# A change to a kernel

A Trainium2 kernel in Tile for eight cores. Each change is traced through the code before it is run; then its result is given, and at the end why.

## The inputs

From the reference program:

~~~python
D_MODEL = 1024
BATCH = 1
SEQ = 2048
DEPTH = 1
D_SSM = D_MODEL
SSM_HEAD_DIM = 64
SSM_HEADS = D_SSM // SSM_HEAD_DIM
SSM_GROUPS = 2
SSM_STATE = 128
CONV_WIDTH = 5
CHUNK = 128
D_XBC = D_SSM + 2 * SSM_GROUPS * SSM_STATE
ATTN_HEAD_DIM = 64
ATTN_HEADS = D_MODEL // ATTN_HEAD_DIM
ATTN_KV_HEADS = 4
D_ATTN = ATTN_HEADS * ATTN_HEAD_DIM
D_KV = ATTN_KV_HEADS * ATTN_HEAD_DIM
WINDOW = 128
BLOCK = 128
D_MIX = D_SSM + D_ATTN
D_FF = 4 * D_MODEL
EPS = 1e-6
IN_SIZES = (D_SSM, D_XBC, 2 * SSM_HEADS, D_ATTN, D_KV, D_KV)
D_IN = sum(IN_SIZES)
IN_OFFSETS = tuple(int(o) for o in np.cumsum(IN_SIZES)[:-1])
kernel_name = "hybrid_ssd_swa_encoder_layer"
_drawn_inputs = setup_float32
def setup_float32(seed: int = 0) -> dict:
    key = jax.random.key(0)
    ks = jax.random.split(key, 18)
    f32 = jnp.float32
    nrm = lambda k, shape, scale: jax.random.normal(k, shape, f32) * scale
    gain = lambda k, shape: 1.0 + 0.05 * jax.random.normal(k, shape, f32)
    dt0 = jnp.exp(jax.random.uniform(ks[5], (DEPTH, 2, SSM_HEADS), f32,
                                     jnp.log(1e-3), jnp.log(1e-1)))
    dt_bias = dt0 + jnp.log(-jnp.expm1(-dt0))
    a_log = jnp.log(jax.random.uniform(ks[6], (DEPTH, 2, SSM_HEADS), f32, 1.0, 16.0))
    return {
        "x": nrm(ks[0], (BATCH, SEQ, D_MODEL), 1.0),
        "norm_mix_pre": gain(ks[1], (DEPTH, D_MODEL)),
        "w_in": nrm(ks[2], (DEPTH, D_MODEL, D_IN), D_MODEL ** -0.5),
        "conv_w": nrm(ks[3], (DEPTH, CONV_WIDTH, D_XBC), CONV_WIDTH ** -0.5),
        "conv_b": nrm(ks[4], (DEPTH, D_XBC), 0.01),
        "dt_bias": dt_bias,
        "a_log": a_log,
        "d_skip": gain(ks[7], (DEPTH, SSM_HEADS)),
        "ssm_norm": gain(ks[8], (DEPTH, D_SSM)),
        "attn_sink": nrm(ks[9], (DEPTH, ATTN_HEADS), 0.5),
        "w_out": nrm(ks[10], (DEPTH, D_MIX, D_MODEL), D_MIX ** -0.5),
        "norm_mix_post": gain(ks[11], (DEPTH, D_MODEL)),
        "norm_mlp_pre": gain(ks[12], (DEPTH, D_MODEL)),
        "w_up": nrm(ks[13], (DEPTH, D_MODEL, D_FF), D_MODEL ** -0.5),
        "w_down": nrm(ks[14], (DEPTH, D_FF, D_MODEL), D_FF ** -0.5),
        "norm_mlp_post": gain(ks[15], (DEPTH, D_MODEL)),
    }
def setup_float32(seed=0):
    import zlib
    import numpy as np
    out = dict(_drawn_inputs(seed))
    spreads = {}
    factors = {'conv_b': 4.877, 'd_skip': 3.48, 'attn_sink': 8.0}
    for name, (base, spread) in spreads.items():
        noise = np.random.default_rng([zlib.crc32(name.encode()), seed]).standard_normal(out[name].shape)
        drawn = base * np.exp(spread * noise) if base else spread * noise
        out[name] = __import__('jax').numpy.asarray(drawn.astype(out[name].dtype))
    for name, factor in factors.items():
        out[name] = (out[name] * factor).astype(out[name].dtype)
    return out
def setup_inputs():
    return {k: jnp.asarray(v).astype(jnp.bfloat16) for k, v in setup_float32(0).items()}
~~~

## The kernel

This version passes the check below.

~~~python
import numpy as np
import ml_dtypes
import concourse.bass as bass
import concourse.tile as tile
from concourse import mybir
from concourse.libnrt import PhysicalAddress, get_dma_mask_from_physical, logical_to_physical_core_id
AF = mybir.ActivationFunctionType
OP = mybir.AluOpType
BF = mybir.dt.bfloat16
FH = mybir.dt.float16
F32 = mybir.dt.float32
EPS = 1e-6
D = 1024
NH = 16
def input_shard_spec():
    return {}
def _consts():
    i = np.arange(128)
    le = (i[:, None] <= i[None, :]).astype(np.float64)
    ge = (i[:, None] >= i[None, :]).astype(np.float64)
    lt = (i[:, None] < i[None, :]).astype(np.float64)
    gt = (i[:, None] > i[None, :]).astype(np.float64)
    cb = np.eye(128).astype(ml_dtypes.bfloat16)
    ch = np.concatenate([gt, lt, le, ge, np.ones((128, 128))], 1).astype(np.float16)
    q = i[:, None]
    k = np.arange(384)[None, :]
    dist = np.abs(k - 128 - q)
    pc = np.zeros((8, 128, 2, 384), np.float32)
    fl = np.ones((8, 128, 20), np.float32)
    for r in range(8):
        for c in range(2):
            key = (2 * r + c) * 128 + k - 128
            ok = (dist <= 128) & (key >= 0) & (key < 2048)
            pc[r, :, c] = np.where(ok, -dist, -(2.0 ** 30))
    for h in range(NH):
        slope = 2.0 ** (-8.0 * (h + 1) / NH)
        fl[:, (h % 2) * 64:(h % 2) * 64 + 64, 4 + h // 2] = 0.125 / slope
    fl[:, :, 12:] = -0.5
    fl[0, :, 0] = 0.0
    fl[7, :, 3] = 0.0
    return cb, ch, pc.astype(ml_dtypes.bfloat16), fl
def kernel(tc, ins, outs):
    nc = tc.nc
    V, S, G, T = nc.vector, nc.scalar, nc.gpsimd, nc.tensor
    cbn, chn, pcn, fln = _consts()
    cb_d = nc.inline_tensor(cbn, "c_bf")
    ch_d = nc.inline_tensor(chn, "c_fh")
    pc_d = nc.inline_tensor(pcn, "c_dist")
    fl_d = nc.inline_tensor(fln, "c_flag")
    from contextlib import ExitStack
    st = ExitStack()
    wp = st.enter_context(tc.tile_pool(name="w", bufs=6))
    cp = st.enter_context(tc.tile_pool(name="const", bufs=1))
    ps = st.enter_context(tc.psum_pool(name="ps", bufs=8))
    NB = {"pj": 2, "s": 2, "pt": 2, "sd": 2}
    def psum(tag, shape, dt=F32, name="ps"):
        return ps.tile(shape, dt, name=name, tag=tag, bufs=NB[tag])
    def flat(ap):
        return ap.rearrange("p a b -> p (a b)")
    p_small = st.enter_context(tc.tile_pool(name="small", bufs=4))
    p1c = ExitStack()
    p1 = p1c.enter_context(tc.tile_pool(name="p1", bufs=1))
    p1r = p1c.enter_context(tc.tile_pool(name="p1r", bufs=2))
    wi, wo, wu, wd = ins["w_in"][0], ins["w_out"][0], ins["w_up"][0], ins["w_down"][0]
    def w_load(src, n, name, after=None):
        k = src.shape[0] // 128
        t = wp.tile([128, k, n], BF, name=name, tag="w")
        dm = nc.sync.dma_start(out=t[:], in_=src.rearrange("(c p) n -> p c n", p=128))
        if after is not None:
            tc.add_manual_dep(dm.ins, after.ins.name, mybir.DependencyInfo(mybir.DependencyClass.Sync, mybir.DependencyReason.DATA),
                              reason="weights behind the state exchange")
        return t
    hT = p1.tile([128, 8, 512], BF, name="hT")
    pid = nc.sync.partition_id()
    x = ins["x"]
    def k2tile(shape, name, dt=BF):
        return p1.tile(shape, dt, name=name, tag="k2", bufs=9)
    xt = [k2tile([128, D], f"x{j}") for j in range(4)]
    offs = [(pid * 256 + 1920) % 2048, pid * 256, pid * 256 + 128, (pid * 256 + 256) % 2048]
    vec = cp.tile([84, 128], BF, name="vec")
    nc.scalar.dma_start(out=vec[0:8, :], in_=ins["norm_mix_pre"][0].rearrange("(c p) -> c p", p=128))
    cb = cp.tile([128, 128], BF, name="cb")
    nc.scalar.dma_start(out=cb[:], in_=cb_d[:, :])
    nc.scalar.dma_start(out=vec[8:68, :], in_=ins["conv_w"][0].rearrange("t (c p) -> (t c) p", p=128))
    for j in (1, 2):
        nc.sync.dma_start(out=xt[j][:], in_=x[0, bass.ds(offs[j], 128), :])
    flag = cp.tile([128, 20], F32, name="flag")
    nc.sync.dma_start(out=flag[:], in_=fl_d[bass.ds(pid, 1)].rearrange("a p n -> p (a n)"))
    w_q = [w_load(wi[:, 2592:3104], 512, "w_q0")]
    for j in (0, 3):
        nc.sync.dma_start(out=xt[j][:], in_=x[0, bass.ds(offs[j], 128), :])
    w_dt = cp.tile([128, 8, 32], BF, name="w_dt")
    nc.sync.dma_start(out=w_dt[:], in_=wi[:, 2560:2592].rearrange("(c p) n -> p c n", p=128))
    w_bc = w_load(wi[:, 2048:2560], 512, "w_bc")
    ident = cb[:, 0:128]
    nhalf = flag[:, 12:20]
    nc.scalar.dma_start(out=vec[68:76, :], in_=ins["ssm_norm"][0].rearrange("(c p) -> c p", p=128))
    nc.scalar.dma_start(out=vec[76:84, :], in_=ins["norm_mlp_pre"][0].rearrange("(c p) -> c p", p=128))
    def bc_load(name, ap, n, dt=BF):
        t = cp.tile([128, n], dt, name=name)
        nc.sync.dma_start(out=t[:], in_=ap.partition_broadcast(128))
        return t
    dtb = bc_load("dtb", ins["dt_bias"][0].rearrange("a h -> (a h)"), 32)
    alg = bc_load("alg", ins["a_log"][0].rearrange("a h -> (a h)"), 32)
    ch = cp.tile([128, 640], FH, name="ch")
    nc.sync.dma_start(out=ch[:], in_=ch_d[:, :])
    gt_h, lt_h, le_h, ge_h, ones_h = (ch[:, 128 * i:128 * i + 128] for i in range(5))
    cbr = cp.tile([12, 128], BF, name="cbr")
    nc.sync.dma_start(out=cbr[:], in_=ins["conv_b"][0].rearrange("(c p) -> c p", p=128))
    dskb = cp.tile([128, 8], BF, name="dskb")
    for a in range(2):
        nc.sync.dma_start(out=dskb[64 * a:64 * a + 64, :], in_=ins["d_skip"][0].rearrange("(c a) -> a c", a=2)[a].partition_broadcast(64))
    w_q.append(w_load(wi[:, 3104:3616], 512, "w_q1"))
    w_kv = w_load(wi[:, 3616:4128], 512, "w_kv")
    dist = cp.tile([128, 2, 384], BF, name="dist")
    nc.sync.dma_start(out=dist[:], in_=pc_d[bass.ds(pid, 1)].rearrange("a p c n -> p (a c) n"))
    snk = bc_load("snk", ins["attn_sink"][0], NH)
    w_xs = [w_load(wi[:, 1024 + 512 * i:1536 + 512 * i], 512, f"w_xs{i}") for i in range(2)]
    w_z = [w_load(wi[:, 512 * i:512 * i + 512], 512, f"w_z{i}") for i in range(2)]
    w_o = [w_load(wo[512 * i:512 * i + 512, :], D, f"w_o{i}") for i in (2, 3, 0, 1)]
    vps = psum("sd", [128, 84], BF, "vps")
    T.transpose(vps[:], vec[:], ident[0:84, 0:84])
    vecT = cp.tile([128, 84], F32, name="vecT")
    V.tensor_copy(vecT[:], vps[:])
    nmix, nssm, nmlp = vecT[:, 0:8], vecT[:, 68:76], vecT[:, 76:84]
    cwh = cp.tile([128, 60], F32, name="cwh")
    V.tensor_scalar(cwh[:], vecT[:, 8:68], 0.5, None, op0=OP.mult)
    def rstd_of(ss, name, scale=1.0 / D, eps=EPS, n=1):
        v = p_small.tile([128, n], F32, name=name + "v", tag="rs_v")
        V.tensor_scalar(v[:], ss, scale, eps, op0=OP.mult, op1=OP.add)
        r = p_small.tile([128, n], F32, name=name + "r", tag="rs_r")
        G.tensor_tensor(r[:], v[:], nhalf[:, 0:n], op=OP.pow)
        return r
    hts = [k2tile([128, D], f"h{j}") for j in range(4)]
    for pair in ((1, 2), (0, 3)):
        for j in pair:
            ss = p_small.tile([128, 1], F32, name=f"ss{j}", tag="ss")
            junk = p1r.tile([128, D], BF, name=f"junk{j}", tag="r2", bufs=3)
            if j in (1, 0):
                S.activation(junk[:], xt[j][:], AF.Square, accum_out=ss[:])
            else:
                V.scalar_tensor_tensor(junk[:], xt[j][:], 1.0, xt[j][:], op0=OP.mult, op1=OP.mult, accum_out=ss[:])
            r = rstd_of(ss[:], f"rx{j}")
            if j in (0, 3):
                V.tensor_scalar(hts[j][:], xt[j][:], r[:], flag[:, j:j + 1], op0=OP.mult, op1=OP.mult)
            else:
                V.tensor_scalar(hts[j][:], xt[j][:], r[:], None, op0=OP.mult)
        for cc_ in range(2):
            tp_ = psum("s" if cc_ else "pt", [128, 4, 2, 128], BF, f"hps{pair[0]}{cc_}")
            for c4 in range(4):
                c = 4 * cc_ + c4
                for n, j in enumerate(pair):
                    T.transpose(tp_[:, c4, n, :], hts[j][:, 128 * c:128 * c + 128], ident)
                if pair[0] == 1:
                    dst, src = hT[:, c, 128:384], flat(tp_[:, c4])
                else:
                    dst, src = hT[:, c, :].rearrange("p (a b) -> p a b", b=128)[:, 0::3, :], tp_[:, c4]
                if c % 2 == 0:
                    V.tensor_scalar(dst, src, nmix[:, c:c + 1], None, op0=OP.mult)
                else:
                    S.activation(dst, src, AF.Copy, scale=nmix[:, c:c + 1])
    dps = psum("sd", [128, 2, 32], F32, "dps")
    for t in range(2):
        for c in range(8):
            T.matmul(dps[:, t, :], hT[:, c, 128 + 128 * t:256 + 128 * t], w_dt[:, c, :], start=c == 0, stop=c == 7)
    qT = p1.tile([128, 8, 256], BF, name="qT")
    def q_proj(i):
        pp = psum("pj", [128, 256], F32, f"qps{i}")
        for c in range(8):
            T.matmul(pp[:], w_q[i // 4][:, c, 128 * (i % 4):128 * (i % 4) + 128], hT[:, c, 128:384], start=c == 0, stop=c == 7)
        S.activation(qT[:, i, :], pp[:], AF.Copy, scale=flag[:, 4 + i:5 + i])
    for i in range(4):
        q_proj(i)
    u = p1.tile([128, 2, 32], F32, name="u")
    V.tensor_tensor(u[:], dps[:], dtb[:].unsqueeze(1).to_broadcast([128, 2, 32]), op=OP.add)
    au = p1.tile([128, 2, 32], F32, name="au")
    S.activation(au[:], u[:], AF.Abs)
    S.activation(au[:], au[:], AF.Exp, scale=-1.0)
    S.activation(au[:], au[:], AF.Ln, bias=1.0)
    dt = p1.tile([128, 2, 32], F32, name="dt")
    V.scalar_tensor_tensor(dt[:], u[:], 0.0, au[:], op0=OP.max, op1=OP.add)
    aexp = p1.tile([128, 32], F32, name="aexp")
    S.activation(aexp[:], alg[:], AF.Exp)
    dA0 = p1.tile([128, 2, 32], F32, name="dA0")
    V.scalar_tensor_tensor(dA0[:], dt[:], -1.0, aexp[:].unsqueeze(1).to_broadcast([128, 2, 32]), op0=OP.mult, op1=OP.mult)
    dA = p1.tile([128, 2, 32], FH, name="dA")
    V.tensor_scalar(dA[:], dA0[:], -60000.0, None, op0=OP.max)
    dAf = p1.tile([128, 2, 32], F32, name="dAf")
    V.tensor_copy(dAf[:], dA[:])
    nsnk = p1.tile([128, NH], F32, name="nsnk")
    V.tensor_scalar(nsnk[:], snk[:], -1.0, None, op0=OP.mult)
    dec = p1.tile([128, 2, 96], F32, name="dec")
    for c in range(2):
        eps_ = psum("sd", [128, 96], F32, f"eps{c}")
        T.matmul(eps_[:, 0:16], le_h, dA[:, c, 0:16], start=True, stop=True)
        T.matmul(eps_[:, 16:32], ge_h, dA[:, c, 16:32], start=True, stop=True)
        T.matmul(eps_[:, 32:48], gt_h, dA[:, c, 0:16], start=True, stop=True)
        T.matmul(eps_[:, 48:64], lt_h, dA[:, c, 16:32], start=True, stop=True)
        T.matmul(eps_[:, 64:96], ones_h, dA[:, c, :], start=True, stop=True)
        S.activation(dec[:, c, :], eps_[:], AF.Exp)
    wfb = p1.tile([128, 2, 32], F32, name="wfb")
    V.tensor_tensor(wfb[:], dec[:, :, 32:64], dt[:], op=OP.mult)
    mixT = cp.tile([128, 16, 256], BF, name="mixT")
    bcn = p1.tile([128, 4, 256], BF, name="bcn")
    xs = p1.tile([128, 8, 256], BF, name="xs")
    kT = p1.tile([128, 4, 512], BF, name="kT")
    vt = p1.tile([128, 4, 4, 65], BF, name="vt")
    def att_proj():
        for gp in range(2):
            pp = psum("pj", [128, 512], F32, f"kps{gp}")
            for c in range(8):
                T.matmul(pp[:], w_kv[:, c, 128 * gp:128 * gp + 128], hT[:, c, :], start=c == 0, stop=c == 7)
            V.tensor_copy(kT[0:64, 2 * gp, :], pp[0:64, :])
            V.tensor_copy(kT[64:128, 2 * gp + 1, :], pp[64:128, :])
            nc.scalar.dma_start(out=kT[64:128, 2 * gp, :], in_=kT[0:64, 2 * gp, :])
            nc.scalar.dma_start(out=kT[0:64, 2 * gp + 1, :], in_=kT[64:128, 2 * gp + 1, :])
        V.memset(vt[:, :, :, 64:65], 1.0)
        for j in range(4):
            pp = psum("pj", [128, 4, 64], F32, f"vps{j}")
            for c in range(8):
                T.matmul(flat(pp[:]), hT[:, c, 128 * j:128 * j + 128], w_kv[:, c, 256:512], start=c == 0, stop=c == 7)
            S.copy(vt[:, j, :, 0:64], pp[:])
        for i in range(4, 8):
            q_proj(i)
    class Att:
        def __init__(self, c, g):
            self.c, self.g = c, g
            self.sp = {}
        def score(self, j):
            c, g, h = self.c, self.g, 4 * self.g + j
            if j == 0:
                self.nm = p1r.tile([128, 4], F32, name=f"nm{c}{g}", tag="nm")
                self.P = p1r.tile([128, 4, 384], BF, name=f"P{c}{g}", tag="P", bufs=2)
            hs = slice(64 * (h % 2), 64 * (h % 2) + 64)
            self.sp[j] = psum("s", [128, 384], F32, f"sp{c}{h}")
            T.matmul(self.sp[j][:], qT[hs, h // 2, 128 * c:128 * c + 128], kT[hs, g, 128 * c:128 * c + 384], start=True, stop=True)
        def prob(self, j):
            c, g, h = self.c, self.g, 4 * self.g + j
            slope = 2.0 ** (-8.0 * (h + 1) / NH)
            sb = p1r.tile([128, 384], F32, name=f"sb{c}{h}", tag="sb", bufs=2)
            V.tensor_tensor_reduce(sb[:], self.sp[j][:], dist[:, c, :], -slope, nsnk[:, h:h + 1], OP.add, OP.min, self.nm[:, j:j + 1])
            S.activation(self.P[:, j, :], sb[:], AF.Exp, bias=self.nm[:, j:j + 1], scale=-1.0)
        def sink(self):
            c, g = self.c, self.g
            self.es = p1r.tile([128, 4], F32, name=f"es{c}{g}", tag="es")
            V.tensor_tensor(self.es[:], self.nm[:], snk[:, 4 * g:4 * g + 4], op=OP.add)
            S.activation(self.es[:], self.es[:], AF.Exp)
        def turn(self, jj, eng=None):
            c, g = self.c, self.g
            if jj == 0:
                self.PT = p1r.tile([128, 4, 3, 128], BF, name=f"PT{c}{g}", tag="PT", bufs=2)
            tp_ = psum("pt", [128, 2, 3, 128], BF, f"ptp{c}{g}{jj}")
            for j in range(2):
                for kb in range(3):
                    T.transpose(tp_[:, j, kb, :], self.P[:, 2 * jj + j, 128 * kb:128 * kb + 128], ident)
            o, i_ = self.PT[:, 2 * jj:2 * jj + 2].rearrange("p a b c -> p (a b c)"), tp_[:].rearrange("p a b c -> p (a b c)")
            if eng is None:
                eng = V if jj == 0 and g % 2 == 0 else S
            if eng is V:
                V.tensor_copy(o, i_)
            else:
                S.copy(o, i_)
        def av(self):
            c, g = self.c, self.g
            op_ = psum("pt", [128, 4, 65], F32, f"op{c}{g}")
            for j in range(4):
                for kb in range(3):
                    T.matmul(op_[:, j, :], self.PT[:, j, kb, :], vt[:, c + kb, g, :], start=kb == 0, stop=kb == 2)
            den = p1r.tile([128, 4], F32, name=f"den{c}{g}", tag="den")
            V.tensor_tensor(den[:], self.es[:], op_[:, :, 64], op=OP.add)
            V.reciprocal(den[:], den[:])
            self.ya = p1r.tile([128, 256], BF, name=f"ya{c}{g}", tag="ya")
            V.tensor_tensor(self.ya[:].rearrange("p (j d) -> p j d", j=4), op_[:, :, 0:64],
                            den[:].unsqueeze(2).to_broadcast([128, 4, 64]), op=OP.mult)
        def store(self):
            c, g = self.c, self.g
            yp = psum("pt", [128, 2, 128], BF, f"yap{c}{g}")
            for ct in range(2):
                T.transpose(yp[:, ct, :], self.ya[:, 128 * ct:128 * ct + 128], ident)
            S.copy(mixT[:, 8 + 2 * g:10 + 2 * g, 128 * c:128 * c + 128], yp[:])
    def attention(c, gs):
        for g in gs:
            at = Att(c, g)
            for j in range(4):
                at.score(j)
                at.prob(j)
            at.sink()
            at.turn(0)
            at.turn(1)
            at.av()
            at.store()
    diags = {}
    def diag_of(ct):
        dg = p1.tile([128, 5, 128], BF, name=f"diag{ct}", tag="diag", bufs=4)
        for tp in range(5):
            sc = cwh[:, tp * 12 + ct:tp * 12 + ct + 1]
            if tp == 4:
                S.activation(dg[:, tp, :], ident, AF.Copy, scale=sc)
            elif tp % 2 == 1:
                V.tensor_scalar(dg[:, tp, :], ident, sc, None, op0=OP.mult)
            else:
                G.tensor_scalar(dg[:, tp, :], ident, sc, 1.0, op0=OP.mult, op1=OP.mult)
        return dg
    def xbc(ct):
        if ct >= 8:
            w, o = w_bc, (ct - 8) * 128
        else:
            w, o = w_xs[ct // 4], (ct % 4) * 128
        dg = diag_of(ct)
        pp = psum("pj", [128, 260], F32, f"xbc{ct}")
        for c in range(8):
            T.matmul(pp[:], w[:, c, o:o + 128], hT[:, c, 126:386], start=c == 0, stop=c == 7)
        xb = p1r.tile([128, 260], BF, name=f"xb{ct}", tag="xb", bufs=3)
        if ct % 2 == 0:
            V.tensor_copy(xb[:], pp[:])
        else:
            S.copy(xb[:], pp[:])
        cps = psum("sd", [128, 256], F32, f"cps{ct}")
        for tp in range(5):
            T.matmul(cps[:], dg[:, tp, :], xb[:, tp:tp + 256], start=tp == 0, stop=False)
        T.matmul(cps[:], cbr[:], ident[0:12, ct:ct + 1].to_broadcast([12, 256]), start=False, stop=True)
        th = p1r.tile([128, 256], BF, name=f"th{ct}", tag="th", bufs=2)
        S.activation(th[:], cps[:], AF.Tanh)
        dst = bcn[:, ct - 8, :] if ct >= 8 else xs[:, ct, :]
        V.scalar_tensor_tensor(dst, th[:], 1.0, cps[:], op0=OP.add, op1=OP.mult)
    L = p1.tile([128, 2, 16, 128], BF, name="L")
    def decay_mats(c):
        for h0 in range(0, 16, 4):
            rf = p1r.tile([128, 4, 128], FH, name=f"rf{c}{h0}", tag="rf", bufs=2)
            rb = p1r.tile([128, 4, 128], FH, name=f"rb{c}{h0}", tag="rb", bufs=2)
            for j in range(4):
                sf, sb_ = dAf[:, c, h0 + j:h0 + j + 1], dAf[:, c, 16 + h0 + j:17 + h0 + j]
                V.tensor_scalar(rf[:, j, :], le_h, sf, None, op0=OP.mult)
                if j == 0:
                    V.tensor_scalar(rb[:, j, :], ge_h, sb_, None, op0=OP.mult)
                else:
                    G.tensor_scalar(rb[:, j, :], ge_h, sb_, 1.0, op0=OP.mult, op1=OP.mult)
            ep = psum("pt", [128, 4, 128], F32, f"ep{c}{h0}")
            T.matmul(flat(ep[:]), gt_h, flat(rf[:]), start=True, stop=False)
            T.matmul(flat(ep[:]), lt_h, flat(rb[:]), start=False, stop=True)
            S.activation(L[:, c, h0:h0 + 4, :], ep[:], AF.Exp)
    V.tensor_scalar(cbr[:], cbr[:], 0.5, None, op0=OP.mult)
    dskf = p1.tile([128, 8], F32, name="dskf")
    V.tensor_copy(dskf[:], dskb[:])
    snd = p1.tile([128, 8, 264], BF, name="snd", tag="snd")
    s0 = p1.tile([128, 2, 1024], BF, name="s0")
    sndv = snd[:, :, 0:256].rearrange("p r (d f) -> p r d f", d=2)
    CBm, Bt = [], []
    for ct in (8, 9, 10, 11):
        xbc(ct)
    att_proj()
    decay_mats(0)
    for c in range(2):
        sl = slice(128 * c, 128 * c + 128)
        btp = psum("sd", [128, 256], BF, f"btp{c}")
        for g in range(2):
            T.transpose(btp[:, 128 * g:128 * g + 128], bcn[:, g, sl], ident)
        bt = p1.tile([128, 256], BF, name=f"bt{c}")
        V.tensor_copy(bt[:], btp[:])
        Bt.append(bt)
        cbp = psum("sd", [128, 2, 128], F32, f"cbp{c}")
        for g in range(2):
            T.matmul(cbp[:, g, :], bcn[:, g, sl], bcn[:, 2 + g, sl], start=True, stop=True)
        cbm = p1.tile([128, 2, 2, 128], BF, name=f"cbm{c}")
        V.tensor_tensor(cbm[:, 0], cbp[:], le_h.unsqueeze(1).to_broadcast([128, 2, 128]), op=OP.mult)
        V.tensor_tensor(cbm[:, 1], cbp[:], ge_h.unsqueeze(1).to_broadcast([128, 2, 128]), op=OP.mult)
        CBm.append(cbm)
    X = [k2tile([128, NH, 64], f"X{c}") for c in range(2)]
    XW = [[k2tile([128, NH, 64], f"xw{d}{c}") for d in range(2)] for c in range(2)]
    XF = [[k2tile([128, NH, 64], f"x{d}{c}") for d in range(2)] for c in range(2)]
    def xmul(eng, out, c, g, coef):
        hh = slice(8 * g, 8 * g + 8)
        eng.tensor_tensor(out[:, hh, :], X[c][:, hh, :], coef[:, hh].unsqueeze(2).to_broadcast([128, 8, 64]), op=OP.mult)
    for g in range(2):
        xbc(4 * g)
        xbc(4 * g + 1)
        attention(0, [2 * g])
        xbc(4 * g + 2)
        xbc(4 * g + 3)
        attention(0, [2 * g + 1])
        if g == 0:
            decay_mats(1)
        tg = "sd" if g else "pt"
        for c in range(2):
            xp = psum(tg, [128, 512], BF, f"xp{c}{g}")
            for ct in range(4):
                T.transpose(xp[:, 128 * ct:128 * ct + 128], xs[:, 4 * g + ct, 128 * c:128 * c + 128], ident)
            S.copy(flat(X[c][:, 8 * g:8 * g + 8, :]), xp[:])
            xmul(V, XW[c][0], c, g, wfb[:, c, 0:16])
            xmul(G, XW[c][1], c, g, wfb[:, c, 16:32])
        for d in range(2):
            first, second = (0, 1) if d == 0 else (1, 0)
            fa = psum(tg, [128, 8, 64], F32, f"sa{d}{g}")
            T.matmul(flat(fa[:]), Bt[first][:, 128 * g:128 * g + 128], flat(XW[first][d][:, 8 * g:8 * g + 8, :]), start=True, stop=True)
            fb = psum(tg, [128, 8, 64], F32, f"sb{d}{g}")
            T.matmul(flat(fb[:]), Bt[second][:, 128 * g:128 * g + 128], flat(XW[second][d][:, 8 * g:8 * g + 8, :]), start=True, stop=True)
            S.copy(s0[:, d, 512 * g:512 * g + 512], flat(fa[:]))
            tm = p1r.tile([128, 8, 64], F32, name=f"stm{d}{g}", tag="pt", bufs=1)
            V.tensor_tensor(tm[:], fa[:],
                            dec[:, second, 64 + 16 * d + 8 * g:64 + 16 * d + 8 * g + 8].unsqueeze(2).to_broadcast([128, 8, 64]),
                            op=OP.mult)
            V.tensor_tensor(sndv[:, 4 * g:4 * g + 4, d, :], tm[:].rearrange("p (r a) b -> p r (a b)", a=2),
                            fb[:].rearrange("p (r a) b -> p r (a b)", a=2), op=OP.add)
    dprod = p1.tile([128, 2, 16], F32, name="dprod")
    V.tensor_tensor(flat(dprod[:]), dec[:, 0, 64:96], dec[:, 1, 64:96], op=OP.mult)
    dpv = dprod[:].rearrange("p d (r a) -> p r d a", a=2)
    dhi = snd[:, :, 256:260].rearrange("p r (d a) -> p r d a", d=2)
    V.tensor_copy(dhi, dpv)
    V.tensor_tensor(snd[:, :, 260:264].rearrange("p r (d a) -> p r d a", d=2), dpv, dhi, op=OP.subtract)
    for c in range(2):
        for d in range(2):
            for g in range(2):
                xmul(G, XF[c][d], c, g, dt[:, c, 16 * d:16 * d + 16])
    dskd = p1.tile([128, 8, 128], BF, name="dskd")
    for ct in range(8):
        S.activation(dskd[:, ct, :], ident, AF.Copy, scale=dskf[:, ct:ct + 1])
    rcv = p1.tile([128, 8, 264], BF, name="rcv")
    grp = [list(range(8))]
    with tc.collective(replica_groups=grp, shared_outs=[rcv[:]], sems=1) as cc:
        (sem,) = cc.sems
        cc.remote_dma_broadcast_einops(rcv[:], snd[:], remote_sem=sem, rearrange="R p S f -> S p R f")
        cc.wait_inc(sem, 16, acquire=[rcv[:]])
    ret = p1.tile([128, 8, 2, 2, 64], BF, name="ret", tag="snd")
    rv = rcv[:, :, 0:256].rearrange("p r (d a f) -> p r d a f", d=2, a=2)
    rdt = p1.tile([128, 8, 4], F32, name="rdt")
    rd = rdt[:].rearrange("p r (d a) -> p r d a", d=2)
    rcv2 = p1.tile([128, 8, 256], BF, name="rcv2")
    pv = rcv2[:].rearrange("p r (d f) -> p r d f", d=2)
    def scan():
        G.memset(ret[:, 0, 0], 0.0)
        G.memset(ret[:, 7, 1], 0.0)
        V.tensor_tensor(rdt[:], rcv[:, :, 256:260], rcv[:, :, 260:264], op=OP.add)
        for i in range(7):
            for d in range(2):
                r, to = (i, i + 1) if d == 0 else (7 - i, 6 - i)
                if i == 0:
                    V.tensor_copy(ret[:, to, d], rv[:, r, d])
                else:
                    for a in range(2):
                        V.scalar_tensor_tensor(ret[:, to, d, a], ret[:, r, d, a], rd[:, r, d, a:a + 1], rv[:, r, d, a],
                                               op0=OP.mult, op1=OP.add)
    def exchange_back():
        with tc.collective(replica_groups=grp, shared_outs=[rcv2[:]], sems=1) as cc:
            (sem,) = cc.sems
            cc.remote_dma_broadcast_einops(rcv2[:], ret[:].rearrange("p r d a f -> p r (d a f)"), remote_sem=sem,
                                           rearrange="R p S f -> S p R f")
            cc.wait_inc(sem, 16, acquire=[rcv2[:]])
    eoff = p1.tile([128, 2, 32], F32, name="eoff")
    for d in range(2):
        first, second = (0, 1) if d == 0 else (1, 0)
        dd = slice(16 * d, 16 * d + 16)
        V.tensor_copy(eoff[:, first, dd], dec[:, first, dd])
        V.tensor_tensor(eoff[:, second, dd], dec[:, second, dd], dec[:, first, 64 + 16 * d:80 + 16 * d], op=OP.mult)
    zg = [p1.tile([128, D], BF, name=f"zg{t}") for t in range(2)]
    zp = {}
    def gate_mm(t, i):
        zp[t, i] = psum("pj", [128, 512], F32, f"zps{t}{i}")
        for c in range(8):
            T.matmul(zp[t, i][:], hT[:, c, 128 + 128 * t:256 + 128 * t], w_z[i][:, c, :], start=c == 0, stop=c == 7)
        zp[t, i, "th"] = th = p1r.tile([128, 512], BF, name=f"zth{t}{i}", tag="yc", bufs=2)
        S.activation(th[:], zp[t, i][:], AF.Tanh, scale=0.5)
    def gate_mul(t, i):
        V.scalar_tensor_tensor(zg[t][:, 512 * i:512 * i + 512], zp[t, i, "th"][:], 1.0, zp[t, i][:], op0=OP.add, op1=OP.mult)
    ydiag, Ms, yz, sq, off_mm = {}, {}, {}, {}, {}
    def state_mm(c, g, d, state, tag="s"):
        op_ = psum(tag, [128, 8, 64], F32, f"yo{c}{g}{d}")
        op_mm = T.matmul(flat(op_[:]), bcn[:, 2 + g, 128 * c:128 * c + 128], state, start=True, stop=True)
        off_mm[c, g, d, tag] = op_mm
        return op_
    def state_scale(c, g, d, op_, decay):
        t = p1r.tile([128, 8, 64], BF, name=f"yt{c}{g}{d}", tag=f"yt{d}", bufs=2 - d)
        V.tensor_tensor(t[:], op_[:], decay[:, c, 16 * d + 8 * g:16 * d + 8 * g + 8].unsqueeze(2).to_broadcast([128, 8, 64]), op=OP.mult)
        return t
    def state_acc(c, g, t, last):
        T.matmul(flat(ydiag[c, g][:]), ident, flat(t[:]), start=False, stop=last)
    def decay_mul(c, g, eng):
        for q in range(2):
            h0 = 8 * g + 4 * q
            Mf = p1r.tile([128, 4, 128], BF, name=f"Mf{c}{h0}", tag="Mf", bufs=2)
            Mb = p1r.tile([128, 4, 128], BF, name=f"Mb{c}{h0}", tag="Mb", bufs=2)
            for d, M in ((0, Mf), (1, Mb)):
                eng.tensor_tensor(M[:], L[:, c, h0:h0 + 4, :], CBm[c][:, d, g, :].unsqueeze(1).to_broadcast([128, 4, 128]), op=OP.mult)
            Ms[c, g, q] = (Mf, Mb)
    def ssd_diag(c, g):
        sl = slice(128 * c, 128 * c + 128)
        yp = ydiag[c, g] = psum("sd", [128, 8, 64], F32, f"yp{c}{g}")
        for q in range(2):
            Mf, Mb = Ms[c, g, q]
            for j in range(4):
                h = 8 * g + 4 * q + j
                if j % 2 == 0:
                    T.matmul(flat(yp[:, 4 * q + j:4 * q + j + 2, :]), xs[:, h // 2, sl], dskd[:, h // 2, :], start=(q == 0 and j == 0), stop=False)
                T.matmul(yp[:, 4 * q + j, :], Mf[:, j, :], XF[c][0][:, h, :], start=False, stop=False)
                T.matmul(yp[:, 4 * q + j, :], Mb[:, j, :], XF[c][1][:, h, :], start=False, stop=False)
    def local_mm(c, g, tag):
        d = 0 if c == 1 else 1
        return state_mm(c, g, d, s0[:, d, 512 * g:512 * g + 512], tag)
    def local_add(c, g, op_):
        state_acc(c, g, state_scale(c, g, 0 if c == 1 else 1, op_, dec), False)
    def gated(c, g):
        if g == 0:
            sq[c] = p_small.tile([128, 2], F32, name=f"yss2{c}", tag="ss2")
            yz[c] = p1r.tile([128, NH, 64], BF, name=f"yz{c}", tag="r2", bufs=3)
        hh = slice(8 * g, 8 * g + 8)
        V.tensor_tensor(yz[c][:, hh, :], ydiag[c, g][:], zg[c][:].rearrange("p (h d) -> p h d", d=64)[:, hh, :], op=OP.mult)
        junk = p1r.tile([128, 512], BF, name=f"yjunk{c}{g}", tag="yc", bufs=2)
        S.activation(junk[:], flat(yz[c][:, hh, :]), AF.Square, accum_out=sq[c][:, g:g + 1])
    def ssd_off(c, fill):
        o = [state_mm(c, 0, d, pv[:, 0:4, d, :]) for d in range(2)]
        t = [state_scale(c, 0, d, o[d], eoff) for d in range(2)]
        fill(2)
        state_acc(c, 0, t[0], False)
        o = [state_mm(c, 1, 0, pv[:, 4:8, 0, :])]
        state_acc(c, 0, t[1], True)
        o.append(state_mm(c, 1, 1, pv[:, 4:8, 1, :]))
        t = [state_scale(c, 1, 0, o[0], eoff)]
        gated(c, 0)
        t.append(state_scale(c, 1, 1, o[1], eoff))
        fill(2)
        state_acc(c, 1, t[0], False)
        fill(3)
        state_acc(c, 1, t[1], True)
        gated(c, 1)
    def ssd_rstd(c):
        ss = p_small.tile([128, 1], F32, name=f"yss{c}", tag="ss")
        V.tensor_tensor(ss[:], sq[c][:, 0:1], sq[c][:, 1:2], op=OP.add)
        return rstd_of(ss[:], f"ry{c}", scale=1.0 / D, eps=4 * EPS)
    def ssd_norm(c, r, tag):
        sl = slice(128 * c, 128 * c + 128)
        yn = p1r.tile([128, D], BF, name=f"yn{c}", tag="r2", bufs=3)
        V.tensor_scalar(yn[:], flat(yz[c][:]), r[:], None, op0=OP.mult)
        yp2 = psum(tag, [128, 8, 128], BF, f"ysp{c}")
        for ct in range(8):
            T.transpose(yp2[:, ct, :], yn[:, 128 * ct:128 * ct + 128], ident)
        V.tensor_tensor(mixT[:, 0:4, sl], yp2[:, 0:4], nssm[:, 0:4].unsqueeze(2).to_broadcast([128, 4, 128]), op=OP.mult)
        for ct in range(4, 8):
            S.activation(mixT[:, ct, sl], yp2[:, ct, :], AF.Copy, scale=nssm[:, ct:ct + 1])
    x1 = [cp.tile([128, D], F32, name=f"x1_{t}") for t in range(2)]
    h2T = cp.tile([128, 8, 256], BF, name="h2T")
    def post_a(t, halves, wb, nm):
        ss2 = p_small.tile([128, 2], F32, name=f"{nm}ss{t}", tag="ss2")
        pws = []
        for i in range(2):
            jk = cp.tile([128, 512], BF, name=f"{nm}jk{t}{i}", tag="h2")
            S.activation(jk[:], halves[i][:], AF.Square, accum_out=ss2[:, i:i + 1])
            pw = cp.tile([128, 512], F32, name=f"{nm}pw{t}{i}", tag="pw", bufs=2)
            V.tensor_tensor(pw[:], halves[i][:], wb[:, 512 * i:512 * i + 512], op=OP.mult)
            pws.append(pw)
        ss = p_small.tile([128, 1], F32, name=f"{nm}s{t}", tag="ss")
        V.tensor_tensor(ss[:], ss2[:, 0:1], ss2[:, 1:2], op=OP.add)
        return pws, rstd_of(ss[:], f"{nm}r{t}")
    def post_b(pr, resid, out_t):
        pws, r = pr
        for i in range(2):
            s = slice(512 * i, 512 * i + 512)
            V.scalar_tensor_tensor(out_t[:, s], pws[i][:], r[:], resid[:, s], op0=OP.mult, op1=OP.add)
    def post(t, halves, wb, resid, out_t, nm):
        post_b(post_a(t, halves, wb, nm), resid, out_t)
    mx = {}
    def mix_part(t, n, i):
        if t not in mx:
            mx[t] = [psum("pj", [128, 512], F32, f"mx{t}{i_}") for i_ in range(2)]
        T.matmul(mx[t][i][:], mixT[:, (n + 8) % 16, 128 * t:128 * t + 128], w_o[n // 4][:, n % 4, 512 * i:512 * i + 512], start=n == 0, stop=n == 15)
    def h2_rstd(t):
        ss2 = p_small.tile([128, 2], F32, name=f"h2ss{t}", tag="ss2")
        for i in range(2):
            jk = cp.tile([128, 512], BF, name=f"h2jk{t}{i}", tag="h2")
            S.activation(jk[:], x1[t][:, 512 * i:512 * i + 512], AF.Square, accum_out=ss2[:, i:i + 1])
        ss = p_small.tile([128, 1], F32, name=f"h2s{t}", tag="ss")
        V.tensor_tensor(ss[:], ss2[:, 0:1], ss2[:, 1:2], op=OP.add)
        return rstd_of(ss[:], f"h2r{t}")
    def h2_out(t, r):
        tk = slice(128 * t, 128 * t + 128)
        h2 = cp.tile([128, D], BF, name=f"h2_{t}", tag="h2")
        V.tensor_scalar(h2[:, 0:512], x1[t][:, 0:512], r[:], None, op0=OP.mult)
        S.activation(h2[:, 512:1024], x1[t][:, 512:1024], AF.Copy, scale=r[:])
        for i in range(2):
            hp = psum("pt", [128, 4, 128], BF, f"h2p{t}{i}")
            for ct in range(4):
                T.transpose(hp[:, ct, :], h2[:, 512 * i + 128 * ct:512 * i + 128 * ct + 128], ident)
            if i == 0:
                V.tensor_tensor(h2T[:, 0:4, tk], hp[:], nmlp[:, 0:4].unsqueeze(2).to_broadcast([128, 4, 128]), op=OP.mult)
            else:
                for ct in range(4):
                    S.activation(h2T[:, 4 + ct, tk], hp[:, ct, :], AF.Copy, scale=nmlp[:, 4 + ct:5 + ct])
    wpost = k2tile([128, D], "wpost")
    nc.sync.dma_start(out=wpost[:], in_=ins["norm_mix_post"][0].partition_broadcast(128))
    xres = [None, k2tile([128, D], "xr1"), k2tile([128, D], "xr2")]
    for j in (1, 2):
        nc.sync.dma_start(out=xres[j][:], in_=x[0, bass.ds(offs[j], 128), :])
    fillers = []
    def fill(n):
        for _ in range(min(n, len(fillers))):
            fillers.pop(0)()
    def mix_fill(t, ns):
        fillers.extend((lambda n=n, i=i: mix_part(t, n, i)) for i in range(2) for n in ns)
    ET = mybir.EngineType
    with tc.manual_schedule(engines={ET.PE, ET.DVE, ET.Activation}):
        at = [Att(1, g) for g in range(4)]
        at[0].score(0)
        at[0].score(1)
        at[0].prob(0)
        at[0].prob(1)
        gate_mm(0, 0)
        at[0].score(2)
        at[0].score(3)
        at[0].prob(2)
        at[0].prob(3)
        at[0].sink()
        gate_mul(0, 0)
        gate_mm(0, 1)
        decay_mul(0, 1, V)
        at[0].turn(0)
        at[0].turn(1, S)
        gate_mul(0, 1)
        ssd_diag(0, 1)
        o1 = local_mm(0, 1, "s")
        at[0].av()
        local_add(0, 1, o1)
        at[1].score(0)
        at[1].score(1)
        decay_mul(0, 0, G)
        scan()
        exchange_back()
        gate_mm(1, 0)
        at[0].store()
        gate_mm(1, 1)
        ssd_diag(0, 0)
        o0 = local_mm(0, 0, "pt")
        local_add(0, 0, o0)
        at[1].prob(0)
        at[1].prob(1)
        gate_mul(1, 0)
        mix_fill(0, range(8))
        fill(1)
        ssd_off(0, fill)
        gate_mul(1, 1)
        r = ssd_rstd(0)
        at[1].score(2)
        at[1].score(3)
        at[1].prob(2)
        at[1].prob(3)
        fill(3)
        ssd_norm(0, r, "pt")
        at[1].sink()
        at[1].turn(0, S)
        fill(99)
        at[1].turn(1, S)
        mix_fill(0, range(8, 16))
        at[2].score(0)
        at[2].score(1)
        at[2].prob(0)
        at[2].prob(1)
        fill(4)
        at[1].av()
        at[2].score(2)
        fill(2)
        at[2].score(3)
        at[2].prob(2)
        fill(2)
        at[1].store()
        at[2].prob(3)
        at[2].sink()
        decay_mul(1, 0, G)
        fill(2)
        at[3].score(0)
        at[2].turn(0, S)
        at[3].prob(0)
        fill(2)
        at[3].score(1)
        at[3].prob(1)
        at[2].turn(1, S)
        fill(2)
        at[3].score(2)
        at[3].prob(2)
        fill(99)
        at[2].av()
        at[3].score(3)
        at[3].prob(3)
        at[3].sink()
        pr = post_a(0, mx[0], wpost, "mx")
        at[2].store()
        ssd_diag(1, 0)
        at[3].turn(0, S)
        decay_mul(1, 1, V)
        at[3].turn(1, S)
        post_b(pr, xres[1], x1[0])
        o = [local_mm(1, g, "s") for g in range(2)]
        ssd_diag(1, 1)
        at[3].av()
        local_add(1, 0, o[0])
        local_add(1, 1, o[1])
        r2 = h2_rstd(0)
        at[3].store()
        mix_fill(1, range(8))
        ssd_off(1, fill)
        h2_out(0, r2)
        r = ssd_rstd(1)
        fill(99)
        ssd_norm(1, r, "s")
        mix_fill(1, range(8, 16))
        fill(99)
        post(1, mx[1], wpost, xres[2], x1[1], "mx")
        h2_out(1, h2_rstd(1))
    p1c.close()
    p2 = st.enter_context(tc.tile_pool(name="p2", bufs=1, reuse_waits="tile"))
    fT = p2.tile([128, 32, 256], BF, name="fT")
    w_u = [w_load(wu[:, 512 * i:512 * i + 512], 512, f"w_u{i}", off_mm[0, 0, 1, "s"] if i == 0 else None) for i in range(8)]
    w_d = []
    for i in range(8):
        t = p2.tile([128, 4, D], BF, name=f"w_d{i}")
        nc.sync.dma_start(out=t[:], in_=wd[512 * i:512 * i + 512, :].rearrange("(c p) n -> p c n", p=128))
        w_d.append(t)
    wmlp = p2.tile([128, D], BF, name="wmlp")
    nc.sync.dma_start(out=wmlp[:], in_=ins["norm_mlp_post"][0].partition_broadcast(128))
    def up(f, tk, n):
        pp = psum(("sd", "s")[f % 2], [128, 2, n], F32, f"up{f}_{tk.start}")
        for a in range(2):
            ff = 2 * f + a
            for c in range(8):
                T.matmul(pp[:, a, :], w_u[ff // 4][:, c, 128 * (ff % 4):128 * (ff % 4) + 128], h2T[:, c, tk], start=c == 0, stop=c == 7)
        rl = p2.tile([128, 2, n], F32, name=f"rl{f}_{tk.start}", tag="rl", bufs=3)
        S.activation(rl[:], pp[:], AF.Relu)
        V.tensor_tensor(fT[:, 2 * f:2 * f + 2, tk], rl[:], pp[:], op=OP.mult)
    NS = 8
    for tk in (slice(0, 128), slice(128, 256)):
        for f in range(NS):
            up(f, tk, 128)
    for f in range(NS, 16):
        up(f, slice(0, 256), 256)
    dst = outs[0][0].rearrange("(r t p) f -> t p r f", r=8, t=2)
    every = [p2.tile([128, 7, D], BF, name=f"every{t}") for t in range(2)]
    for t in range(2):
        for r in range(7):
            V.memset(every[t][:, r, :], 0.0)
    def gather(cc, t, yo):
        for arm in tc.SwitchCoreId([mybir.EngineType.Pool], n=256):
            rank = arm.logical % 8
            def phys(r):
                return logical_to_physical_core_id(arm.logical - rank + r, arm.node_id_4)
            if rank == 0:
                cc.wait_entry_barrier(synchronizes=[every[t][:]])
                total = sum(bin(get_dma_mask_from_physical(phys(r), phys(0))).count("1") for r in range(1, 8))
                for i in range(2):
                    cc.wait_inc(cc.sems[2 * t + i], total, acquire=[every[t][:, :, 512 * i:512 * i + 512]])
            else:
                pa = PhysicalAddress.from_phys(phys(0), node_id=arm.node_id_4)
                for i in range(2):
                    s = slice(512 * i, 512 * i + 512)
                    cc.remote_dma(every[t][:, rank - 1, s], yo[:, s], remote_sem=cc.sems[2 * t + i], pid=pa.pnc, routing_id=pa.rid,
                                  dma_engine_mask=get_dma_mask_from_physical(phys(rank), phys(0)))
    with tc.collective(replica_groups=grp, shared_outs=[every[0][:], every[1][:]], sems=4) as cc:
        for t in range(2):
            tk = slice(128 * t, 128 * t + 128)
            halves = []
            for i in range(2):
                pp = psum("pj" if t == 0 else "pt", [128, 512], F32, f"dn{t}{i}")
                for k in range(32):
                    T.matmul(pp[:], fT[:, k, tk], w_d[k // 4][:, k % 4, 512 * i:512 * i + 512], start=k == 0, stop=k == 31)
                halves.append(pp)
            yo = p2.tile([128, D], BF, name=f"yo{t}", tag="yo")
            post(t, halves, wmlp, x1[t], yo, "dn")
            nc.scalar.dma_start(out=dst[t, :, 0, :], in_=yo[:])
            gather(cc, t, yo)
            for i in range(2):
                s = slice(512 * i, 512 * i + 512)
                nc.sync.dma_start(out=dst[t, :, 1:8, s], in_=every[t][:, :, s])
    st.close()
~~~

## The check

Each version is built for the chip and then run in the instruction-level simulator with its race detector on. The run must end, and the outputs must be finite and agree with the reference within bounds. A version can fail by a data race, a semaphore race, a deadlock, NaN or inf, wrong values, a read of memory that it has not written, or a refusal by the build. The simulator fills memory that was never written with NaN and refuses most reads of bytes that still belong to an earlier tile. Tile gives a tile its slot at its first write; tiles of one tag take their slots in the order in which the code first writes them, while other ready work may be reordered; a deadlock over slots is found when the kernel is built.

## Change 1, to the kernel above

~~~diff
--- before.py
+++ after.py
@@ -479,7 +479,11 @@
             Mf = p1r.tile([128, 4, 128], BF, name=f"Mf{c}{h0}", tag="Mf", bufs=2)
             Mb = p1r.tile([128, 4, 128], BF, name=f"Mb{c}{h0}", tag="Mb", bufs=2)
             for d, M in ((0, Mf), (1, Mb)):
-                eng.tensor_tensor(M[:], L[:, c, h0:h0 + 4, :], CBm[c][:, d, g, :].unsqueeze(1).to_broadcast([128, 4, 128]), op=OP.mult)
+                mi = eng.tensor_tensor(M[:], L[:, c, h0:h0 + 4, :], CBm[c][:, d, g, :].unsqueeze(1).to_broadcast([128, 4, 128]), op=OP.mult)
+                if eng is G and c:
+                    tc.add_manual_dep(mi.ins, off_mm[0, 0, 0, "s"].ins.name,
+                                      mybir.DependencyInfo(mybir.DependencyClass.NoSync, mybir.DependencyReason.DATA),
+                                      reason="behind the state exchange")
             Ms[c, g, q] = (Mf, Mb)
     def ssd_diag(c, g):
         sl = slice(128 * c, 128 * c + 128)
@@ -532,9 +536,9 @@
         yp2 = psum(tag, [128, 8, 128], BF, f"ysp{c}")
         for ct in range(8):
             T.transpose(yp2[:, ct, :], yn[:, 128 * ct:128 * ct + 128], ident)
-        V.tensor_tensor(mixT[:, 0:4, sl], yp2[:, 0:4], nssm[:, 0:4].unsqueeze(2).to_broadcast([128, 4, 128]), op=OP.mult)
-        for ct in range(4, 8):
-            S.activation(mixT[:, ct, sl], yp2[:, ct, :], AF.Copy, scale=nssm[:, ct:ct + 1])
+        for k in range(2):
+            cs = slice(4 * k, 4 * k + 4)
+            V.tensor_tensor(mixT[:, cs, sl], yp2[:, cs], nssm[:, cs].unsqueeze(2).to_broadcast([128, 4, 128]), op=OP.mult)
     x1 = [cp.tile([128, D], F32, name=f"x1_{t}") for t in range(2)]
     h2T = cp.tile([128, 8, 256], BF, name="h2T")
     def post_a(t, halves, wb, nm):
@@ -615,14 +619,14 @@
         gate_mul(0, 1)
         ssd_diag(0, 1)
         o1 = local_mm(0, 1, "s")
-        at[0].av()
-        local_add(0, 1, o1)
         at[1].score(0)
-        at[1].score(1)
         decay_mul(0, 0, G)
         scan()
         exchange_back()
+        at[0].av()
         gate_mm(1, 0)
+        local_add(0, 1, o1)
+        at[1].score(1)
         at[0].store()
         gate_mm(1, 1)
         ssd_diag(0, 0)
@@ -632,67 +636,65 @@
         at[1].prob(1)
         gate_mul(1, 0)
         mix_fill(0, range(8))
-        fill(1)
+        fill(2)
+        at[1].turn(0, S)
         ssd_off(0, fill)
-        gate_mul(1, 1)
-        r = ssd_rstd(0)
         at[1].score(2)
         at[1].score(3)
         at[1].prob(2)
         at[1].prob(3)
-        fill(3)
-        ssd_norm(0, r, "pt")
+        r = ssd_rstd(0)
+        gate_mul(1, 1)
         at[1].sink()
-        at[1].turn(0, S)
-        fill(99)
-        at[1].turn(1, S)
-        mix_fill(0, range(8, 16))
         at[2].score(0)
         at[2].score(1)
+        fill(4)
+        at[1].turn(1, S)
+        ssd_norm(0, r, "pt")
+        fill(99)
+        mix_fill(0, range(8, 16))
         at[2].prob(0)
         at[2].prob(1)
-        fill(4)
         at[1].av()
         at[2].score(2)
-        fill(2)
         at[2].score(3)
+        fill(3)
+        at[2].turn(0, V)
         at[2].prob(2)
-        fill(2)
-        at[1].store()
         at[2].prob(3)
         at[2].sink()
+        at[1].store()
         decay_mul(1, 0, G)
+        fill(3)
+        at[3].score(0)
+        at[3].score(1)
+        at[3].prob(0)
+        at[3].prob(1)
         fill(2)
-        at[3].score(0)
-        at[2].turn(0, S)
-        at[3].prob(0)
+        at[2].turn(1, S)
+        at[3].score(2)
+        at[3].score(3)
         fill(2)
-        at[3].score(1)
-        at[3].prob(1)
-        at[2].turn(1, S)
-        fill(2)
-        at[3].score(2)
+        at[2].av()
+        at[3].turn(0, V)
         at[3].prob(2)
-        fill(99)
-        at[2].av()
-        at[3].score(3)
         at[3].prob(3)
         at[3].sink()
+        fill(99)
+        at[2].store()
         pr = post_a(0, mx[0], wpost, "mx")
-        at[2].store()
         ssd_diag(1, 0)
-        at[3].turn(0, S)
         decay_mul(1, 1, V)
         at[3].turn(1, S)
-        post_b(pr, xres[1], x1[0])
         o = [local_mm(1, g, "s") for g in range(2)]
-        ssd_diag(1, 1)
         at[3].av()
         local_add(1, 0, o[0])
+        ssd_diag(1, 1)
         local_add(1, 1, o[1])
-        r2 = h2_rstd(0)
         at[3].store()
         mix_fill(1, range(8))
+        post_b(pr, xres[1], x1[0])
+        r2 = h2_rstd(0)
         ssd_off(1, fill)
         h2_out(0, r2)
         r = ssd_rstd(1)
~~~

### Trace

1. The diff, hunk by hunk.
 - `decay_mul`: keeps the `tensor_tensor` handle as `mi`. For Pool with `c` = 1 it adds a NoSync edge to `off_mm[0, 0, 0, "s"]`. It touches tags `Mf` and `Mb`.
 - `ssd_norm`: the second half of `mixT[:, 0:8, sl]` moves from four ScalarE copies to one VectorE multiply that reads PSUM `yp2` and `nssm`.
 - Schedule, first part: `at[0].av()`, `local_add(0, 1, o1)` and `at[1].score(1)` move behind `scan()` and `exchange_back()`. Tags `pt`, `s`, `yt1`.
 - Schedule, second part: `fill(1)` becomes `fill(2)` and `at[1].turn(0, S)` goes ahead of `ssd_off(0, fill)`. `gate_mul(1, 1)` goes behind two scores, two probs and `ssd_rstd(0)`. Later turns, fills, stores and `post_b` are reordered. Tags `pj`, `s`, `pt`, `P`, `PT`, `yc`, `r2`, `pw`.

2. Manual edge. Can the key be missing? `decay_mul(1, 0, G)` is called after `ssd_off(0, fill)`, whose first `state_mm(0, 0, 0, ...)` uses the default tag "s" and stores that key. `decay_mul(0, 0, G)` has `c` = 0 and skips the lookup; `decay_mul(1, 1, V)` fails `eng is G`. Can the edge form a cycle? The matmul needs `rcv2`, whose wait sits in `exchange_back()`, ahead of these four Pool multiplies in the code. No path runs from them back to that matmul. The edge closes.

3. `ssd_norm`. For k=1, `cs` is 4:8. `yp2[:, 4:8]` is [128, 4, 128] bf16 and `nssm[:, 4:8]` broadcasts to the same shape. There is one tensor input from PSUM, and a bf16 read there is legal on VectorE; the output is in SBUF. Chunks 0 to 7 are all written. This one is sound.

4. First schedule part, on the two `s` slots. After at[0]'s scores the first writes are `o1`, `sp` of at[1] head 0, then head 1. Head 1 needs the slot of `o1`, freed by the VectorE scale in `local_add(0, 1, o1)`, which is now written just before `score(1)`. That scale needs only `o1` and `dec`, and on VectorE it follows `scan()` and the `av` work. The `av` matmuls precede `gate_mm(1, 0)` on the PE and read only PT and `vt`. `scan()` waits on the first exchange, sent before the manual block. `ret` shares tag `snd` with the sent buffer and has nothing to do with these PE steps. No loop appears.

5. `pj` before the fills, two slots. `zps00` and `zps01` are read by `gate_mul(0, 0)` and `gate_mul(0, 1)`, both ahead of `scan()`. `gate_mm(1, 0)` and `gate_mm(1, 1)` then take the slots as `zps10` and `zps11`. `gate_mul(1, 0)` stands before `fill(2)` and frees `zps10`. `zps11` stays held: its last reader is `zp[t, i][:]` in `gate_mul(1, 1)`.

6. Which fillers run before that reader? `mix_fill(0, range(8))` builds `for i in range(2) for n in ns`, with i outermost: entries 1 to 8 are i=0 with n = 0..7, and entry 9 is i=1, n=0. Entries 1 to 8 write `mx[0][0]`; entry 9 is the first write of `mx[0][1]`, so that is where this tile takes its slot.
 - `fill(2)` before `ssd_off`: entries 1, 2. `mx[0][0]` takes the slot of `zps10`.
 - First `fill(2)` inside: entries 3, 4.
 - Second `fill(2)`: entries 5, 6.
 - `fill(3)`: entries 7, 8 and 9.
 The old count was 1 + 2 + 2 + 3 = 8, exactly the i=0 half; the new one is 9.

7. Can entry 9 get a `pj` slot? One slot holds `mx[0][0]`, which lives until `post_a(0, mx[0], ...)`, far later. The other holds `zps11`, released only after `gate_mul(1, 1)` on VectorE. Each is one of the two `NB["pj"]` buffers, and no other `pj` tile can give one up. So on the PE entry 9 waits for `gate_mul(1, 1)`.

8. Can `gate_mul(1, 1)` run while the PE waits? The block is `tc.manual_schedule(engines={ET.PE, ET.DVE, ET.Activation})`, so these three engines keep the written order. On the PE, right behind entry 9, stands `state_acc(c, 1, t[1], True)`, the closing matmul into `ydiag[0, 1]`. On VectorE, `gated(0, 1)` reads `ydiag[c, g][:]`, so it needs that matmul. It stands ahead of `at[1].prob(2)`, `at[1].prob(3)`, `ssd_rstd(0)` and `gate_mul(1, 1)`. The cycle is: entry 9 waits for `gate_mul(1, 1)`; that is behind `gated(0, 1)`; that waits for the last `state_acc`; that is behind entry 9. The two probs add a second loop: their scores are on the PE after `ssd_off`, also behind entry 9.

9. Could the cycle be escaped? Another slot is not available, because `bufs=NB[tag]` is 2 for `pj`. Taking slots at the `tile()` call would make `mx[0][1]` wait even earlier. In the old order entry 9 lay in the `fill(3)` after `gate_mul(1, 1)`, where the slot was free, so no such loop existed.

10. Remaining places, briefly. `at[1].turn(0, S)` reads `P[:, 0:2]`, written by the preceding probs 0 and 1, and its `pt` slot comes from `yap` of at[0], copied earlier by ScalarE. `at[2].turn(0, V)` and `at[3].turn(0, V)` follow probs 0 and 1 of their groups. `at[1].store()` follows `at[1].av()`. `post_b` still precedes `h2_rstd(0)`, which reads `x1[0]`. None is met before the loop in step 8.

11. Forecast. The manual edge and the VectorE half of `ssd_norm` look legal. The slot cycle on `pj` between the ninth mix matmul and `gate_mul(1, 1)` holds on every schedule that respects the fixed engine orders, and it should be found when the kernel is built, before any numbers exist. A deadlock is expected.

Verdict before the run: it deadlocks (chance of passing: 3 in 100).

### Result

The version deadlocked.

~~~text
concourse.bass_interp.DeadlockException: Deadlock detected!
Tile mx01_1539 (needed by I-1581, InstMatmult from kernel.py::567) is waiting for a slot of tag 'pj' of pool 'ps' (bufs=2); all of that tag's slots are held by mx00_1538, zps11_1494.
Tile w_u2_2052 (needed by I-2053, InstDMACopy from kernel.py::68) is waiting for a slot of tag 'w' of pool 'w' (bufs=6); all of that tag's slots are held by w_o0_169, w_o1_171, w_o2_165, w_o3_167, w_u0_2048, w_u1_2050.
If the tiles on a line above must be live at the same time, raise bufs= for their tag or give some of them another tag.
Core 0, ins I-1582, InstMatmult from kernel.py::475 deadlocked waiting for instruction I-1581, InstMatmult from kernel.py::567 to start in instruction I-1582
Core 0, ins I-1583, InstTensorTensor from kernel.py::509 deadlocked waiting for instruction I-1582, InstMatmult from kernel.py::475 to complete in instruction I-1583
Core 0, ins I-1585, InstActivation from kernel.py::511 deadlocked waiting for instruction I-1583, InstTensorTensor from kernel.py::509 to complete in instruction I-1585
Core 0, ins I-1587, InstMatmult from kernel.py::236 deadlocked waiting for instruction I-1582, InstMatmult from kernel.py::475 to start in instruction I-1587
Core 0, ins I-1589, InstMatmult from kernel.py::236 deadlocked waiting for instruction I-1587, InstMatmult from kernel.py::236 to start in instruction I-1589
Core 0, ins I-1591, InstCustomDveAnt from kernel.py::241 deadlocked waiting for instruction I-1587, InstMatmult from kernel.py::236 to complete in instruction I-1591
Core 0, ins I-1591, InstCustomDveAnt from kernel.py::241 deadlocked waiting for instruction I-1583, InstTensorTensor from kernel.py::509 to start in instruction I-1591
Core 0, ins I-1592, InstActivation from kernel.py::242 deadlocked waiting for instruction I-1591, InstCustomDveAnt from kernel.py::241 to complete in instruction I-1592
[cut]
~~~

## Trying a fix

Steps 6 to 8 found it. Tile `mx01_1539` for I-1581 lacks a `pj` slot, held by `mx00_1538` and `zps11_1494`; I-1582 and I-1583 are the blocked `state_acc` and `gated`. The `w_u2_2052` line follows from unfinished `w_o` readers. At most eight fillers may precede `gate_mul(1, 1)`.

~~~diff
--- before.py
+++ after.py
@@ -637,5 +637,5 @@
         gate_mul(1, 0)
         mix_fill(0, range(8))
-        fill(2)
+        fill(1)
         at[1].turn(0, S)
         ssd_off(0, fill)
~~~

The fills up to the end of `ssd_off(0, fill)` now number 1 + 2 + 2 + 3 = 8, all into `mx[0][0]`. The ninth moves to `fill(4)`, written after `gate_mul(1, 1)`, which frees `zps11`. Recounting `s`, `pt`, `sd`, `P`, `PT`, `yc` and `Mf` over the new order shows no further loop. The remaining risk is a fault that the deadlock hid, such as the manual edge on Pool or an exchange race. Chance of passing: 88 in 100.

The patched version passed the check.

The run confirms that the cycle is gone and that no other fault stops the patched version, which was not run on a chip. The patch cures the fault without adding an order. It gives up one line of the change, the second filler ahead of `at[1].turn(0, S)`. The manual edge and the new `ssd_norm` passed only together with the rest. The limit given before the run, at most eight fillers ahead of `gate_mul(1, 1)`, is too strict. What must number at most eight are the fillers that stand on the PE ahead of the last matmul for which VectorE work before `gate_mul(1, 1)` waits, here that of `at[1].score(3)`. A ninth written between that score and `gate_mul(1, 1)` would wait for the slot without closing a loop.

## Why change 1 failed

A PSUM tile takes its slot at its first write. In a block where PE, VectorE and ScalarE keep the written order, the reader that frees that slot must not stand behind work that waits for that write. The rule follows from `NB`, which gives `pj` two buffers, from slots being given at the first write, and from `tc.manual_schedule`. Before the change, exactly eight fillers stood ahead of `gate_mul(1, 1)`, one for each matmul of the first half.

On a chip. The build stops while the instructions are being ordered, so no program exists and nothing reaches a chip.

The trace in hindsight. The forecast was right. Steps 6 to 8 decided it: the order of the fillers, the count of 9 and the fixed engine orders. Step 4's conclusion that the `s` slots form no loop is borne out, since the patched version keeps that order and passes. Its remark that `ret` "has nothing to do with these PE steps" is false, though: `score(1)` waits for the scale in `local_add(0, 1, o1)`, which stands behind `scan()` on VectorE, and `scan()` writes `ret`. Step 10's "None is met before the loop in step 8" is false too: `at[1].turn(0, S)` is written ahead of `ssd_off(0, fill)`, so it is met first. It does not block, as its operands and its `pt` slot are available there, so the forecast stands.

To carry over. When a filler count, the place of a fill or the place of a slot's last reader changes inside a manually ordered block, number the queued entries and find which one first writes a new PSUM tile; then check that the reader freeing its slot does not stand, on its own engine, behind work that waits for that entry.
